# A change to a kernel

A Trainium2 kernel in Tile for eight cores. Each change is traced through the code before it is run; then its result is given, and at the end why.

## The inputs

From the reference program:

~~~python
D_MODEL = 1024
BATCH = 1
SEQ = 1024
DEPTH = 1
CHUNK = 64
Q_BLOCK = 128
SB_HEAD_DIM = 64
SB_HEADS = D_MODEL // 128
SB_WIDTH = SB_HEADS * SB_HEAD_DIM
SSM_WIDTH = D_MODEL // 2
SSM_GROUP = 16
SSM_GROUPS = SSM_WIDTH // SSM_GROUP
SSM_STATE = 64
N_MEM = 256
XA_HEADS = 4
XA_HEAD_DIM = D_MODEL // XA_HEADS
D_FF = 11 * D_MODEL // 4
CONV_WIDTH = 3
RMS_EPS = 1e-6
IN_WIDTH = 3 * SB_WIDTH + SSM_WIDTH + 2 * D_MODEL
kernel_name = "hybrid_stickbreak_s5_memxattn_convffn"
_drawn_inputs = setup_float32
def setup_float32(seed: int = 0) -> dict:
    key = jax.random.key(0)
    ks = jax.random.split(key, 32)
    L, D, G, P, C = DEPTH, D_MODEL, SSM_GROUPS, SSM_STATE, SSM_GROUP
    gain = lambda k: 1.0 + _normal(k, (L, D), 0.05)
    return {
        "x": _normal(ks[0], (BATCH, SEQ, D), 1.0),
        "mem": _normal(ks[1], (BATCH, N_MEM, D), 1.0),
        "norm_mix_pre": gain(ks[2]),
        "norm_mix_post": gain(ks[3]),
        "w_in": _normal(ks[4], (L, D, IN_WIDTH), D ** -0.5),
        "b_gate": _normal(ks[5], (L, 2 * D), 0.01),
        "ssm_a_re": -0.5 + _normal(ks[6], (L, G, P), 0.01),
        "ssm_a_im": jnp.pi * jnp.arange(P, dtype=jnp.float32)[None, None, :] + _normal(ks[7], (L, G, P), 0.01),
        "ssm_log_dt": jax.random.uniform(ks[8], (L, G), jnp.float32, math.log(1e-3), math.log(1e-1)),
        "ssm_b_re": _normal(ks[9], (L, G, P, C), (2 * C) ** -0.5),
        "ssm_b_im": _normal(ks[10], (L, G, P, C), (2 * C) ** -0.5),
        "ssm_c_re": _normal(ks[11], (L, G, C, P), (2 * P) ** -0.5),
        "ssm_c_im": _normal(ks[12], (L, G, C, P), (2 * P) ** -0.5),
        "ssm_d": _normal(ks[13], (L, SSM_WIDTH), 1.0),
        "ssm_w_glu": _normal(ks[14], (L, SSM_WIDTH, SSM_WIDTH), SSM_WIDTH ** -0.5),
        "ssm_b_glu": _normal(ks[15], (L, SSM_WIDTH), 0.01),
        "w_branch_attn": _normal(ks[16], (L, SB_WIDTH, D), SB_WIDTH ** -0.5),
        "w_branch_ssm": _normal(ks[17], (L, SSM_WIDTH, D), SSM_WIDTH ** -0.5),
        "w_out": _normal(ks[18], (L, D, D), D ** -0.5),
        "norm_xa_pre": gain(ks[19]),
        "norm_xa_post": gain(ks[20]),
        "norm_mem": gain(ks[21]),
        "xa_wq": _normal(ks[22], (L, D, D), D ** -0.5),
        "xa_wk": _normal(ks[23], (L, D, D), D ** -0.5),
        "xa_wv": _normal(ks[24], (L, D, D), D ** -0.5),
        "xa_wo": _normal(ks[25], (L, D, D), D ** -0.5),
        "norm_ffn_pre": gain(ks[26]),
        "norm_ffn_post": gain(ks[27]),
        "ffn_w_up": _normal(ks[28], (L, D, 2 * D_FF), D ** -0.5),
        "ffn_conv_w": _normal(ks[29], (L, CONV_WIDTH, 2 * D_FF), CONV_WIDTH ** -0.5),
        "ffn_conv_b": _normal(ks[30], (L, 2 * D_FF), 0.01),
        "ffn_w_down": _normal(ks[31], (L, D_FF, D), D_FF ** -0.5),
    }
def setup_float32(seed=0):
    import zlib
    import numpy as np
    out = dict(_drawn_inputs(seed))
    spreads = {}
    factors = {'b_gate': 8.0,
     'ssm_a_re': 64.0,
     'ssm_b_re': 3.708,
     'ssm_b_im': 3.676,
     'ssm_c_re': 3.647,
     'ssm_c_im': 3.682,
     'ssm_b_glu': 33.472,
     'ffn_conv_b': 7.978}
    for name, (base, spread) in spreads.items():
        noise = np.random.default_rng([zlib.crc32(name.encode()), seed]).standard_normal(out[name].shape)
        drawn = base * np.exp(spread * noise) if base else spread * noise
        out[name] = __import__('jax').numpy.asarray(drawn.astype(out[name].dtype))
    for name, factor in factors.items():
        out[name] = (out[name] * factor).astype(out[name].dtype)
    return out
def setup_inputs():
    return {k: jnp.asarray(v).astype(jnp.bfloat16) for k, v in setup_float32(0).items()}
~~~

## The kernel

This version passes the check below. Parts that the changes do not touch are left out, as marked.

~~~python
import numpy as np
import ml_dtypes
from concourse import mybir
import concourse.bass as bass
from concourse.libnrt import PhysicalAddress
from concourse.replica_groups import get_dma_mask_from_physical, logical_to_physical_core_id
AF = mybir.ActivationFunctionType
OP = mybir.AluOpType
BF = mybir.dt.bfloat16
F32 = mybir.dt.float32
AX = mybir.AxisListType
G8 = [list(range(8))]
EPS = 1e-6
MAGIC = 12582912.0
TWO_PI = 6.2831845
NT = 50 + 258
ARMS = 256
def input_shard_spec():
    a8 = ("core_a", "core_b", "hbm")
    ab = ("core_a", "core_b")
    return {
        "mem": (None, "hbm", None),
# ... lines 23 to 35 left out
    }
def _bf16_consts():
    ident = np.eye(128, dtype=np.float32)
    kk = np.arange(128)[:, None]
    cc = np.arange(128)[None, :]
    negtri = -(kk >= cc).astype(np.float32)
    negones = -np.ones((128, 128), np.float32)
    mask = np.where(kk >= cc, -30000.0, 0.0).astype(np.float32)
    return np.concatenate([ident, negtri, negones, mask], axis=1).astype(ml_dtypes.bfloat16)
def _f32_consts():
    top = (np.arange(128) < 64)[:, None]
    offs = [(0.0, -0.25), (0.25, 0.0), (0.5, 0.25), (0.25, 0.5), (0.5, 0.75), (0.75, 0.0)]
# ... lines 48 to 58 left out
def kernel(tc, ins, outs):
    nc = tc.nc
    V, A, PE, GP, SP = nc.vector, nc.scalar, nc.tensor, nc.gpsimd, nc.sync
    cb_d = nc.inline_tensor(_bf16_consts(), "cbf")
    cf_d = nc.inline_tensor(_f32_consts(), "cf32")
    nC = 50 + 50 + 129
    K = 1024
    zones = {"misc": [0, 25 * K], "w": [25 * K, 84 * K], "mn": [84 * K, 116 * K],
             "work": [116 * K, 207 * K + 800], "ffn": [116 * K, 207 * K], "xr": [84 * K, 100 * K], "late": [0, 0]}
    with tc.sbuf_pool(name="S", bufs=1) as S, tc.psum_pool(name="P", bufs=1) as P:
        def T(zone, name, shape, dt=BF, at=None):
            n = 1
            for s in shape[1:]:
                n *= s
            n *= 4 if dt == F32 else 2
            n = (n + 31) // 32 * 32
            if at is None:
                at = zones[zone][0]
                zones[zone][0] += n
                assert zones[zone][0] <= zones[zone][1], (zone, name, zones[zone])
            return S.tile(list(shape), dt, name=name, offset=at)
        def MM(name="mm", shape=(128, 512), dt=F32):
            return P.tile(list(shape), dt, name=name, tag="mm", bufs=4)
        def TP(name="tp"):
            return P.tile([128, 1024], BF, name=name, tag="tp", bufs=2)
        def ACC(name="acc"):
            return P.tile([128, 512], F32, name=name, tag="acc", bufs=2)
        def mm(out, l, r, s, e):
            PE.matmul(out, l, r, start=s, stop=e)
        def xchg(dst, src, rearrange=None, repeat=None, **kw):
            with tc.collective(replica_groups=G8, shared_outs=[dst[:]], sems=1) as cc:
                (r_,) = cc.sems
                if rearrange is not None:
                    n = cc.remote_dma_broadcast_einops(kw.pop("dview", dst[:]), src, remote_sem=r_, rearrange=rearrange, **kw)
                else:
                    n = cc.remote_dma_broadcast_einops(kw.pop("dview", dst[:]), src, remote_sem=r_, repeat=repeat)
                cc.wait_inc(r_, n, acquire=[dst[:]])
        cb = T("misc", "cb", [128, 512])
        ident, negtri, negones, maskm = [cb[:, i * 128:(i + 1) * 128] for i in range(4)]
# ... lines 98 to 102 left out
        negh = T("misc", "negh", [128, 8], F32)
        bhalf = T("misc", "bhalf", [128, 8], F32)
        ss = T("misc", "ss", [128, 48], F32)
        rs = T("misc", "rs", [128, 48], F32)
# ... lines 107 to 110 left out
        gB = [T("misc", f"gB{i}", [128, 1024]) for i in range(3)]
        gates = T("misc", "gates", [128, 8, 2, 128])
        yall = T("misc", "yall", [128, 4, 128])
        oall = T("misc", "oall", [128, 4, 128])
# ... lines 115 to 118 left out
        wglp = T("w", "wglp", [128, 4, 4, 128])
        wup0 = zones["w"][0]
        sp = T("w", "sp", [128, 4608])
        sps = T("w", "sps", [128, 3584])
        oT = T("w", "oT", [64, 1024])
        wdn = T("w", "wdn", [128, 3, 1024], at=wup0)
        wup = T("w", "wup", [128, 8, 704], at=wup0 + 6144)
        mn0 = zones["mn"][0]
        Mall = T("mn", "Mall", [128, 8, 8, 128], at=mn0)
        Nall = T("mn", "Nall", [128, 8, 1024], at=mn0 + 16 * K)
        xin = T("mn", "xin", [128, 8, 1024])
        junk = T("mn", "junk", [128, 1024])
        junk2 = T("mn", "junk2", [128, 1024])
        cf = T("mn", "cf", [128, nC])
        ph = T("mn", "ph", [128, 4, NT], F32)
        mag = T("mn", "mag", [128, 4, 50], F32)
        braw = T("mn", "braw", [128, 2, 4, 16])
        craw = T("mn", "craw", [64, 4, 64])
        rows_a = T("work", "rows_a", [16, 128])
        rows_c = T("work", "rows_c", [34, 128])
        rows_b = T("work", "rows_b", [4, 768])
        hT = T("work", "hT", [128, 8, 1024])
        wi = T("work", "wi", [128, 8, 4, 64])
        wg = T("work", "wg", [128, 8, 2, 128])
        dtl = T("work", "dtl", [128, 4])
        memt = T("mn", "memt", [128, 1024])
        zones["late"] = [zones["work"][0], zones["work"][0] + 16 * K]
        wq = T("work", "wq", [128, 8, 256])
        wk = T("work", "wk", [128, 8, 256])
        wv = T("work", "wv", [128, 8, 256])
        wo = T("work", "wo", [128, 2, 1024])
        kT = T("work", "kTv", [128, 4, 128])
        def rowsrc(ap):
            return ap.rearrange("(r c) -> r c", c=128)
        w_in = ins["w_in"][0].rearrange("(k p) n -> p k n", p=128)
# ... lines 154 to 156 left out
        A.dma_start(out=rows_a[8:12, :].rearrange("g (h p) -> g h p", h=2), in_=ins["ssm_a_re"][0].unsqueeze(1).to_broadcast([4, 2, 64]))
        A.dma_start(out=rows_a[12:16, :].rearrange("g (h p) -> g h p", h=2), in_=ins["ssm_a_im"][0].unsqueeze(1).to_broadcast([4, 2, 64]))
        A.dma_start(out=dtl[:], in_=ins["ssm_log_dt"][0:1, :].to_broadcast([128, 4]))
        A.dma_start(out=rows_a[0:8, :], in_=rowsrc(ins["norm_mix_pre"][0]))
        GP.dma_start(out=cb[:], in_=cb_d[:])
        GP.dma_start(out=cf[:], in_=cf_d[:])
        GP.memset(negh[:], -0.5)
        GP.memset(rows_b[:], 0.0)
        pid = SP.partition_id()
        for j in range(4):
            SP.dma_start(out=wi[:, :, j, :], in_=w_in[:, :, bass.ds(pid * 64 + 512 * j, 64)])
        SP.dma_start(out=braw[0:64, 0], in_=ins["ssm_b_re"][0].rearrange("g p c -> p g c"))
        SP.dma_start(out=braw[0:64, 1], in_=ins["ssm_b_im"][0].rearrange("g p c -> p g c"))
        SP.dma_start(out=craw[:, 0:2, :], in_=ins["ssm_c_re"][0].rearrange("g c p -> (g c) p").unsqueeze(1).to_broadcast([64, 2, 64]))
        SP.dma_start(out=craw[:, 2:4, :], in_=ins["ssm_c_im"][0].rearrange("g c p -> (g c) p").unsqueeze(1).to_broadcast([64, 2, 64]))
        SP.dma_start(out=rows_c[30:34, :].rearrange("g (s c) -> g s c", c=16), in_=ins["ssm_d"][0].rearrange("(g c) -> g c", c=16).unsqueeze(1).to_broadcast([4, 8, 16]))
        SP.dma_start(out=rows_c[0:8, :], in_=rowsrc(ins["norm_xa_pre"][0]))
        SP.dma_start(out=rows_c[8:16, :], in_=rowsrc(ins["norm_mem"][0]))
        SP.dma_start(out=rows_c[16:24, :], in_=rowsrc(ins["norm_ffn_pre"][0]))
        SP.dma_start(out=memt[:], in_=ins["mem"][0])
        for w_, nm in ((wk, "xa_wk"), (wv, "xa_wv"), (wq, "xa_wq")):
            SP.dma_start(out=w_[:], in_=ins[nm][0].rearrange("(k p) n -> p k n", p=128))
        SP.dma_start(out=wo[:], in_=ins["xa_wo"][0].rearrange("(k p) n -> p k n", p=128))
        SP.dma_start(out=rows_c[24:28, :].rearrange("k (r a) -> k r a", a=16), in_=ins["ssm_b_glu"][0].rearrange("(r k a) -> k r a", k=4, a=16))
        SP.dma_start(out=rows_c[28:30, :], in_=ins["b_gate"][0].rearrange("(s n) -> s n", s=2)[:, bass.ds(pid * 128, 128)])
        for s in range(2):
            SP.dma_start(out=wg[:, :, s, :], in_=w_in[:, :, bass.ds(pid * 128 + 2048 + 1024 * s, 128)])
        for (w_, nm) in ((wglu, "ssm_w_glu"), (wbs, "w_branch_ssm"), (wba, "w_branch_attn")):
# ... lines 185 to 189 left out
        SP.dma_start(out=wout[:], in_=ins["w_out"][0].rearrange("(k p) n -> p k n", p=128))
# ... lines 191 to 194 left out
        for gv in range(2):
            c0 = 2816 * gv
            SP.dma_start(out=rows_b[0:3, 384 * gv:384 * gv + 352], in_=cws[:, bass.ds(pid * 352 + c0, 352)])
            SP.dma_start(out=rows_b[3:4, 384 * gv:384 * gv + 352], in_=cbs[:, bass.ds(pid * 352 + c0, 352)])
        def rstd(dst, src, eps=EPS):
            V.tensor_scalar(src, src, 1.0 / 1024, eps, OP.mult, OP.add)
            GP.tensor_tensor(dst, src, negh[:, 0:1], OP.pow)
        with tc.manual_schedule(engines={mybir.EngineType.Activation}):
# ... lines 203 to 207 left out
            def xnorm(i):
                xi = xin[:, i, :]
                if i in (0, 2, 4, 5, 7):
                    A.activation(junk[:], xi, AF.Square, accum_out=ss[:, i:i + 1])
                else:
                    V.tensor_tensor_reduce(junk2[:], xi, xi, 1.0, 0.0, OP.mult, OP.add, ss[:, i:i + 1])
                rstd(rs[:, i:i + 1], ss[:, i:i + 1])
                V.tensor_scalar(xi, xi, rs[:, i:i + 1], None, OP.mult)
            def xtrans(g):
                for kp in range(4):
                    tp = TP()
                    tpv = tp[:].rearrange("p (b t) -> p b t", b=2)
                    for b in range(2):
                        for i in range(4):
                            PE.transpose(tpv[:, b, i * 128:(i + 1) * 128],
                                         xin[:, 4 * g + i, (2 * kp + b) * 128:(2 * kp + b + 1) * 128], ident)
                    for b in range(2):
                        k = 2 * kp + b
                        dst = hT[:, k, g * 512:(g + 1) * 512]
                        if b == 0:
                            A.activation(dst, tpv[:, b, :], AF.Copy, scale=g_mix[:, k:k + 1])
                        else:
                            V.tensor_scalar(dst, tpv[:, b, :], g_mix[:, k:k + 1], None, OP.mult)
            for i in range(8):
                xnorm(i)
            xtrans(0)
            dt, lr, fr, f8, r8, tm, den, wre, wim, t2, cre1, cim1 = [small[:, 4 * i:4 * i + 4] for i in range(12)]
# ... lines 235 to 264 left out
            QT = T("work", "QT", [128, 1024])
            KT = T("work", "KT", [128, 1024])
# ... lines 267 to 281 left out
            for c in range(2):
                for kb in range(4 * c + 3, -1, -1):
# ... lines 284 to 286 left out
                    order.append((c, kb))
            def zmm(ps, c, kb, w, stop):
                q0 = (c + 1) * 512 - w
                diag = kb >= 4 * c
                mm(ps[:, 0:w], KT[:, kb * 128:(kb + 1) * 128], QT[:, q0:q0 + w], True, stop and not diag)
                if diag:
                    mm(ps[:, 0:128], ident, maskm, False, stop)
# ... lines 294 to 364 left out
            V.tensor_scalar(cr[64:128], ct[64:128, 1], -1.0, None, OP.mult)
            def outer2(E, a_, b_, dst, ca, ia, cb_, ib):
                tav4 = a_[:].rearrange("p (g m c) -> p g m c", g=4, m=8)
                tbv4 = b_[:].rearrange("p (g m c) -> p g m c", g=4, m=8)
                for (tv, c__, ti) in ((tav4, ca, ia), (tbv4, cb_, ib)):
                    E.tensor_tensor(tv, c__.unsqueeze(2).to_broadcast([128, 4, 8, 16]),
                                    tx[:, :, 8 * ti:8 * ti + 8].unsqueeze(3).to_broadcast([128, 4, 8, 16]), OP.mult)
                E.tensor_tensor(dst, tav4, tbv4, OP.add)
# ... lines 373 to 427 left out
            V.tensor_tensor(ta[:], ysb[:], ysb[:], OP.mult)
            V.tensor_scalar(ta[:], ta[:], 4 * 0.044715, 1.0, OP.mult, OP.add)
            V.tensor_tensor(ta[:], ta[:], ysb[:], OP.mult)
            rstd(rs[:, 8:9], ss[:, 8:9])
            V.tensor_scalar(memt[:], memt[:], rs[:, 8:9], None, OP.mult)
            mT = T("xr", "mT", [128, 8, 128])
            tp = TP()
            for k in range(8):
                PE.transpose(tp[:, k * 128:(k + 1) * 128], memt[:, k * 128:(k + 1) * 128], ident)
            V.tensor_tensor(mT[:], tp[:].rearrange("p (k t) -> p k t", k=8), g_mem.unsqueeze(2).to_broadcast([128, 8, 128]), OP.mult)
            for kt in range(4):
                GP.tensor_copy(wglp[:, kt].rearrange("p k (r a) -> p k r a", a=16), wglu[:, kt, :].rearrange("p (r k a) -> p k r a", k=4, a=16))
            graw = T("xr", "graw", [128, 2, 1024])
            gsb = T("work", "gsb", [128, 8, 2, 128])
            for s in range(2):
                for g in range(2):
                    ps = MM("gps")
                    for k in range(8):
                        mm(ps[:], wg[:, k, s, :], hT[:, k, g * 512:(g + 1) * 512], k == 0, k == 7)
                    A.activation(graw[:, s, g * 512:(g + 1) * 512], ps[:], AF.Identity, scale=0.5, bias=bhalf[:, 4 + s:5 + s])
            wt = [T("xr", f"wt{i}", [128, 512]) for i in range(2)]
            yg = T("xr", "yg", [128, 8, 4, 16])
            yT = T("xr", "yT", [64, 1024])
            pat = dict(rearrange="R (k a) (S f) -> S R a k f", sizes=dict(a=16))
            oTv = oT[:].rearrange("p (r h i) -> p h r i", h=2, i=64)
            for c in range(2):
                oacc = ACC("oacc")
                for n_, kb in enumerate(range(0, 4 * c + 4)):
                    off_, w = spo[c, kb]
                    ps = MM("z2")
                    zmm(ps, c, kb, w, False)
                    last = (c, kb) not in sso
# ... lines 460 to 467 left out
                if c == 0:
                    for s in range(2):
                        A.activation(gsb[:, :, s, :].rearrange("p r (h i) -> p h r i", h=2),
                                     graw[:, s, :].rearrange("p (h r i) -> p h r i", h=2, i=64), AF.Tanh)
                    xchg(gates, gsb[:].rearrange("p r s i -> p (r s i)"), rearrange="R p (S f) -> S p R f",
                         dview=gates[:].rearrange("p r s i -> p r (s i)"))
                    A.activation(tb[:], ta[:], AF.Tanh, scale=2 * 0.7978845608028654)
                    for g in range(4):
                        gsl_ = slice(g * 128, (g + 1) * 128)
                        V.scalar_tensor_tensor(yg[:, :, g, :], tb[:, gsl_].rearrange("p (t c) -> p t c", t=8), 1.0,
                                               ysb[:, gsl_].rearrange("p (t c) -> p t c", t=8), OP.add, OP.mult)
                    tp = TP()
                    for q in range(4):
                        PE.transpose(tp[:, q * 128:(q + 1) * 128], yg[:, 2 * q:2 * q + 2].rearrange("p t g c -> p (t g c)"), ident)
                    yv = yT[:].rearrange("p (r h j q t) -> p h t q r j", h=2, j=8, q=4, t=2)
                    for t_ in range(2):
                        for h in range(2):
                            V.tensor_copy(yv[:, h, t_], tp[t_ * 64:t_ * 64 + 64, 0:512].rearrange("p (q h r j) -> p h q r j", q=4, h=2, j=8)[:, h])
                    xchg(yall, yT[:], dview=yall[:].rearrange_multi_partition("(r a) k f -> r a k f", a=16), **pat)
            xchg(oall, oT[:], dview=oall[:].rearrange_multi_partition("(r a) k f -> r a k f", a=16), **pat)
            ps = MM("kv")
            for i, w_ in enumerate((wk, wv)):
                for e in range(2):
                    o = ps[:, (2 * i + e) * 128:(2 * i + e + 1) * 128]
                    for k in range(8):
                        mm(o, w_[:, k, e * 128:(e + 1) * 128], mT[:, k, :], k == 0, k == 7)
            V.tensor_copy(kT[:].rearrange("p a b -> p (a b)"), ps[:])
            wqT = T("xr", "wqT", [128, 2, 8, 128])
            for e in range(2):
                tp = TP()
                for k in range(8):
                    PE.transpose(tp[:, k * 128:(k + 1) * 128], wq[:, k, e * 128:(e + 1) * 128], ident)
                V.tensor_copy(wqT[:, e].rearrange("p k d -> p (k d)"), tp[:])
            msl = T("work", "msl", [128, 8, 128])
            nsl = T("work", "nsl", [128, 1024])
            V.tensor_scalar(small[:, 52:60], g_xa, 1.0 / 16, None, OP.mult)
            for h in range(2):
                ps = MM("msl")
                for k4 in range(4):
                    k = 4 * h + k4
                    o = ps[:, k4 * 128:(k4 + 1) * 128]
                    mm(o, wqT[:, 0, k, :], kT[:, 0, :], True, False)
                    mm(o, wqT[:, 1, k, :], kT[:, 1, :], False, True)
                V.tensor_tensor(msl[:, 4 * h:4 * h + 4, :], ps[:].rearrange("p (k t) -> p k t", k=4),
                                small[:, 52 + 4 * h:56 + 4 * h].unsqueeze(2).to_broadcast([128, 4, 128]), OP.mult)
            for h in range(2):
                ps = MM("nsl")
                mm(ps[:], kT[:, 2, :], wo[:, 0, h * 512:(h + 1) * 512], True, False)
                mm(ps[:], kT[:, 3, :], wo[:, 1, h * 512:(h + 1) * 512], False, True)
                V.tensor_copy(nsl[:, h * 512:(h + 1) * 512], ps[:])
            mn_cc = tc.collective(replica_groups=G8, shared_outs=[Mall[:], Nall[:]], sems=2)
            cc_mn = mn_cc.__enter__()
            n_m = cc_mn.remote_dma_broadcast_einops(Mall[:].rearrange("p r k m -> p r (k m)"), msl[:].rearrange("p k m -> p (k m)"), remote_sem=cc_mn.sems[0], repeat="R p f -> S p R f")
            n_n = cc_mn.remote_dma_broadcast_einops(Nall[:], nsl[:], remote_sem=cc_mn.sems[1], repeat="R p f -> S p R f")
            for gv in range(2):
                SP.dma_start(out=wup[:, :, gv * 352:gv * 352 + 352],
                             in_=ins["ffn_w_up"][0].rearrange("(k p) n -> p k n", p=128)[:, :, bass.ds(pid * 352 + 2816 * gv, 352)])
            SP.dma_start(out=wdn[:, 0:2, :], in_=ins["ffn_w_down"][0, 0:256].rearrange("(k p) n -> p k n", p=128))
            SP.dma_start(out=wdn[0:96, 2, :], in_=ins["ffn_w_down"][0, 256:352])
            tp = TP()
            for b in range(6):
                PE.transpose(tp[:, 4 * b:4 * b + 4], rows_b[:, b * 128:(b + 1) * 128], ident[0:4, 0:4])
# ... lines 530 to 532 left out
            yh = T(fz, "yh", [128, 4, 128])
            osm = T(fz, "osm", [128, 4, 128])
            mgs = T(fz, "mgs", [128, 8, 128])
            mga = T(fz, "mga", [128, 8, 128])
            V.tensor_scalar(yh[:], yall[:], 0.5, None, OP.mult)
            ps = MM("glu")
            for b in range(4):
                for kt in range(4):
                    mm(ps[:, b * 128:(b + 1) * 128], wglp[:, kt, b, :], yall[:, kt, :], kt == 0, kt == 3)
            for b in range(4):
                A.activation(th[:, b, :], ps[:, b * 128:(b + 1) * 128], AF.Tanh, scale=0.5, bias=bhalf[:, b:b + 1])
            V.scalar_tensor_tensor(osm[:].rearrange("p a b -> p (a b)"), th[:].rearrange("p a b -> p (a b)"), 1.0,
                                   yh[:].rearrange("p a b -> p (a b)"), OP.add, OP.mult)
            for (w_, src, dst, s) in ((wbs, osm, mgs, 1), (wba, oall, mga, 0)):
                for h in range(2):
                    ps = MM("br")
                    for b in range(4):
                        for kt in range(4):
# ... lines 551 to 557 left out
            gf = [T(fz, f"gf{i}", [128, 512]) for i in range(2)]
            def half(t, h):
                return t[:, h * 512:(h + 1) * 512]
            def tree(s4, t2, rows, n, eps, dst):
                if n == 4:
                    V.tensor_tensor(t2[rows, 0:1], s4[rows, 0:1], s4[rows, 1:2], OP.add)
                    V.tensor_scalar(t2[rows, 1:2], s4[rows, 2:3], t2[rows, 0:1], eps, OP.add, OP.add)
                else:
                    V.tensor_scalar(t2[rows, 1:2], s4[rows, 0:1], eps, None, OP.add)
                V.tensor_tensor(s4[rows, n - 1:n], s4[rows, n - 1:n], t2[rows, 1:2], OP.add)
                GP.tensor_tensor(dst, s4[rows, n - 1:n], negh[rows, 0:1], OP.pow)
            def post(accp, res, gb, dst, si, rows=slice(0, 128), eps=EPS):
                s4, t2 = ss[:, si:si + 4], ss[:, si + 4:si + 6]
                for q in range(4):
                    h, o = divmod(q, 2)
                    A.activation(jk[h][rows, o * 256:o * 256 + 256], accp[q][rows, 0:256], AF.Square, scale=1.0 / 32, accum_out=s4[rows, q:q + 1])
                    V.tensor_tensor(gf[h][rows, o * 256:o * 256 + 256], accp[q][rows, 0:256], gb[rows, q * 256:(q + 1) * 256], OP.mult)
                r_ = rs[rows, si:si + 1]
                tree(s4, t2, rows, 4, eps, r_)
                for h in range(2):
                    V.scalar_tensor_tensor(dst[rows, h * 512:(h + 1) * 512], gf[h][rows, :], r_, res[rows, h * 512:(h + 1) * 512], OP.mult, OP.add)
            ALL = slice(0, 128)
            def presq(xn, si):
                s4, t2 = ss[:, si:si + 4], ss[:, si + 4:si + 6]
                for h in range(2):
                    A.activation(jk[h][:], half(xn, h), AF.Square, scale=1.0 / 32, accum_out=s4[:, h:h + 1])
                tree(s4, t2, ALL, 2, EPS, rs[:, si:si + 1])
                return rs[:, si:si + 1]
            macc = [MM("macc") for q in range(4)]
            for q in range(4):
                for k in range(8):
                    mm(macc[q][:, 0:256], mga[:, k, :], wout[:, k, q * 256:(q + 1) * 256], k == 0, k == 7)
            post(macc, xown, gB[0], x1, 10, eps=4 * EPS)
            h2T = T(fz, "h2T", [128, 8, 128])
            tp = TP()
            for k in range(8):
                PE.transpose(tp[:, k * 128:(k + 1) * 128], x1[:, k * 128:(k + 1) * 128], ident)
                if k == 3:
                    A.activation(h2T[:, 0:4, :].rearrange("p k t -> p (k t)"), tp[:, 0:512], AF.Copy)
            V.tensor_copy(h2T[:, 4:8, :].rearrange("p k t -> p (k t)"), tp[:, 512:1024])
            rs2 = presq(x1, 16)
            cc_mn.wait_inc(cc_mn.sems[0], n_m, acquire=[Mall[:]])
            pexp = T(fz, "pexp", [128, 8, 128])
            pT = T(fz, "pT", [128, 8, 128])
            nmx, nb, sm = sm2[:, 0:4], sm2[:, 4:8], sm2[:, 8:12]
            for hh_ in range(2):
# ... lines 604 to 621 left out
                V.tensor_copy(pT[:, 4 * hh_:4 * hh_ + 4, :].rearrange("p a b -> p (a b)"), tp[:, 0:512])
            cc_mn.wait_inc(cc_mn.sems[1], n_n, acquire=[Nall[:]])
            mn_cc.__exit__(None, None, None)
            xacc = [MM("xacc") for q in range(4)]
            for q in range(4):
                for k in range(8):
                    mm(xacc[q][:, 0:256], pT[:, k, :], Nall[:, k, q * 256:(q + 1) * 256], k == 0, k == 7)
            post(xacc, x1, gB[1], x2, 22)
            rs3 = presq(x2, 28)
            h3h = T(fz, "h3h", [128, 1024])
            h3T = [T(fz, f"h3T{j}", [128, 2, 128]) for j in range(4)]
            h3a = [T(fz, f"h3a{j}", [128, 8, 2, 128]) for j in range(4)]
            for h in range(2):
                V.tensor_scalar(half(h3h, h), half(x2, h), rs3, None, OP.mult)
            for j in range(4):
                if j % 2 == 0:
                    tp = TP()
                for e in range(2):
                    k = 2 * j + e
                    PE.transpose(tp[:, (k % 4) * 128:(k % 4 + 1) * 128], h3h[:, k * 128:(k + 1) * 128], ident)
                    tv = tp[:, (k % 4) * 128:(k % 4 + 1) * 128]
                    if e == 0:
                        V.tensor_scalar(h3T[j][:, e, :], tv, g_ffn[:, k:k + 1], None, OP.mult)
                    else:
                        A.activation(h3T[j][:, e, :], tv, AF.Copy, scale=g_ffn[:, k:k + 1])
            with tc.collective(replica_groups=G8, shared_outs=[h3a[j][:] for j in range(4)], sems=4) as cc:
                ns = []
                for j in range(4):
                    ns.append(cc.remote_dma_broadcast_einops(h3a[j][:].rearrange("p r e t -> p r (e t)"), h3T[j][:].rearrange("p e t -> p (e t)"),
                                                             remote_sem=cc.sems[j], repeat="R p f -> S p R f"))
                for j in range(4):
                    cc.wait_inc(cc.sems[j], ns[j], acquire=[h3a[j][:]])
            rowsb = [128, 128, 96]
            U = [T(fz, f"U{b}", [128, 1026]) for b in range(6)]
            act = T(fz, "act", [128, 3, 1024])
            cc_ = [T(fz, f"cc{b}", [128, 512]) for b in range(6)]
            t1_ = [T(fz, f"t1{b}", [128, 512]) for b in range(2)]
            t0_ = [T(fz, f"t0{b}", [128, 512]) for b in range(2)]
            for b in range(6):
                GP.memset(U[b][:, 0:2], 0.0)
            bo = [0, 1, 2, 3, 4, 5]
            def wcol(b):
                gv, j = divmod(b, 3)
                return gv * 352 + j * 128, rowsb[j]
            for h in range(2):
                pss = {}
# ... lines 668 to 674 left out
                for n_, b in enumerate(bo):
# ... lines 676 to 681 left out
                    p_ = pss[b][0:m, :]
                    def wc(t):
                        return cw[0:m, 4 * b + t:4 * b + t + 1]
                    u_ = U[b]
# ... lines 686 to 693 left out
                    if 1 <= n_ <= 3:
                        cg = cc_[n_ - 1][0:rowsb[n_ - 1], :]
                        A.activation(cg, cg, AF.Gelu_apprx_tanh)
                    if gv == 1:
                        V.tensor_tensor(act[0:m, j, 512 * h:512 * h + 512], cc_[j][0:m, :], cc, OP.mult)
            og = T("ffn", "og", [128, 8, 1024], at=mn0)
            GP.memset(og[:], 0.0)
            fin = T("ffn", "fin", [128, 1024])
            part = [[T(fz, f"pt{h}{q}", [128, 8, 4, 64]) for q in range(2)] for h in range(2)]
            recv = [[T("ffn", f"rc{h}{q}", [128, 8, 4, 64], at=mn0 + 16 * K + (2 * h + q) * 4 * K) for q in range(2)] for h in range(2)]
            def down(h, q):
                for b4 in range(4):
                    b = 4 * q + b4
                    ps = MM("dn") if h == 0 else ACC("dn")
                    for j in range(3):
                        m = rowsb[j]
                        mm(ps[:], wdn[0:m, j, b * 128:(b + 1) * 128], act[0:m, j, 512 * h:512 * h + 512], j == 0, j == 2)
                    dst = part[h][q][:, :, b4, :]
                    pv = ps[:].rearrange("p (s i) -> p s i", i=64)
                    if b % 2 == 0:
                        A.activation(dst, pv, AF.Copy)
                    else:
                        V.tensor_copy(dst, pv)
            def send(cc, h, q):
                return cc.remote_dma_broadcast_einops(recv[h][q][:].rearrange("p r b i -> p r (b i)"), part[h][q][:].rearrange("p s b i -> p (s b i)"),
                                                      remote_sem=cc.sems[q], rearrange="R p (S f) -> S p R f")
            def sums(h):
                rows = slice(64 * h, 64 * h + 64)
                fa = [MM("facc") for q in range(4)]
                for q in range(2):
                    for b4 in range(4):
                        b = 4 * q + b4
                        for r in range(8):
                            mm(fa[b // 2][rows, (b % 2) * 128:(b % 2) * 128 + 128], recv[h][q][:, r, b4, :], ident, r == 0, r == 7)
                return fa
            def final(h, fa):
                post(fa, x2, gB[2], fin, 34 + 6 * h, rows=slice(64 * h, 64 * h + 64))
            def chip_phys(arm, r):
                base = arm.logical - arm.logical % 8
                return logical_to_physical_core_id(base + r, arm.node_id_4) % 128
            def gather(cc, h):
                rows = slice(64 * h, 64 * h + 64)
                for arm in tc.SwitchCoreId([mybir.EngineType.Pool], n=ARMS):
                    dst = chip_phys(arm, 0)
                    pa = PhysicalAddress.from_phys(dst, node_id=arm.node_id_4)
                    me = arm.logical % 8
                    cc.remote_dma(og[rows, me, :], fin[rows, :], remote_sem=cc.sems[h], pid=pa.pnc, routing_id=pa.rid,
                                  dma_engine_mask=get_dma_mask_from_physical(arm.pa.phys, dst))
                    if me == 0:
                        total = sum(get_dma_mask_from_physical(chip_phys(arm, r), dst).bit_count() for r in range(8))
                        cc.wait_inc(cc.sems[h], total, acquire=[og[rows]])
                SP.dma_start(out=outs[0][0, 512 * h:512 * h + 512].rearrange("(r p) n -> p r n", p=64), in_=og[rows])
            for h in range(2):
                with tc.collective(replica_groups=G8, shared_outs=[recv[h][q][:] for q in range(2)], sems=2) as cc:
                    ns = []
                    for q in range(2):
                        down(h, q)
                        ns.append(send(cc, h, q))
                        if h == 1 and q == 0:
                            fa0 = sums(0)
                        if h == 1 and q == 1:
                            final(0, fa0)
                    for q in range(2):
                        cc.wait_inc(cc.sems[q], ns[q], acquire=[recv[h][q][:]])
            with tc.collective(replica_groups=G8, shared_outs=[og[:]], sems=2) as cc:
                gather(cc, 0)
                final(1, sums(1))
                gather(cc, 1)
~~~

## The check

Each version is built for the chip and then run in the instruction-level simulator with its race detector on. The run must end, and the outputs must be finite and agree with the reference within bounds. A version can fail by a data race, a semaphore race, a deadlock, NaN or inf, wrong values, a read of memory that it has not written, or a refusal by the build. The simulator fills memory that was never written with NaN and refuses most reads of bytes that still belong to an earlier tile. Tile gives a tile its slot at its first write; tiles of one tag take their slots in the order in which the code first writes them, while other ready work may be reordered; a deadlock over slots is found when the kernel is built.

## Change 1, to the kernel above

~~~diff
--- before.py
+++ after.py
@@ -64,7 +64,7 @@
     nC = 50 + 50 + 129
     K = 1024
     zones = {"misc": [0, 25 * K], "w": [25 * K, 84 * K], "mn": [84 * K, 116 * K],
-             "work": [116 * K, 207 * K + 800], "ffn": [116 * K, 207 * K], "xr": [84 * K, 100 * K], "late": [0, 0]}
+             "work": [116 * K, 207 * K + 800], "ffn": [116 * K + 11264, 207 * K], "xr": [84 * K, 100 * K], "late": [0, 0]}
     with tc.sbuf_pool(name="S", bufs=1) as S, tc.psum_pool(name="P", bufs=1) as P:
         def T(zone, name, shape, dt=BF, at=None):
             n = 1
@@ -85,6 +85,10 @@
             return P.tile([128, 512], F32, name=name, tag="acc", bufs=2)
         def mm(out, l, r, s, e):
             PE.matmul(out, l, r, start=s, stop=e)
+        def fill(n, src):
+            ps = ACC("warm")
+            for i in range(n):
+                mm(ps[:], src[:, 0:128], src[:, 0:512], True, True)
         def xchg(dst, src, rearrange=None, repeat=None, **kw):
             with tc.collective(replica_groups=G8, shared_outs=[dst[:]], sems=1) as cc:
                 (r_,) = cc.sems
@@ -122,7 +126,6 @@
         sps = T("w", "sps", [128, 3584])
         oT = T("w", "oT", [64, 1024])
         wdn = T("w", "wdn", [128, 3, 1024], at=wup0)
-        wup = T("w", "wup", [128, 8, 704], at=wup0 + 6144)
         mn0 = zones["mn"][0]
         Mall = T("mn", "Mall", [128, 8, 8, 128], at=mn0)
         Nall = T("mn", "Nall", [128, 8, 1024], at=mn0 + 16 * K)
@@ -134,10 +137,12 @@
         mag = T("mn", "mag", [128, 4, 50], F32)
         braw = T("mn", "braw", [128, 2, 4, 16])
         craw = T("mn", "craw", [64, 4, 64])
+        work0 = zones["work"][0]
+        hT = T("work", "hT", [128, 8, 1024])
+        wup = T("work", "wup", [128, 8, 704], at=work0)
         rows_a = T("work", "rows_a", [16, 128])
         rows_c = T("work", "rows_c", [34, 128])
         rows_b = T("work", "rows_b", [4, 768])
-        hT = T("work", "hT", [128, 8, 1024])
         wi = T("work", "wi", [128, 8, 4, 64])
         wg = T("work", "wg", [128, 8, 2, 128])
         dtl = T("work", "dtl", [128, 4])
@@ -208,10 +213,11 @@
             def xnorm(i):
                 xi = xin[:, i, :]
                 if i in (0, 2, 4, 5, 7):
-                    A.activation(junk[:], xi, AF.Square, accum_out=ss[:, i:i + 1])
+                    A.activation(junk[:], xi, AF.Square, scale=1.0 / 32, accum_out=ss[:, i:i + 1])
                 else:
-                    V.tensor_tensor_reduce(junk2[:], xi, xi, 1.0, 0.0, OP.mult, OP.add, ss[:, i:i + 1])
-                rstd(rs[:, i:i + 1], ss[:, i:i + 1])
+                    V.tensor_tensor_reduce(junk2[:], xi, xi, 1.0 / 1024, 0.0, OP.mult, OP.add, ss[:, i:i + 1])
+                GP.tensor_scalar(ss[:, i:i + 1], ss[:, i:i + 1], EPS, None, OP.add)
+                GP.tensor_tensor(rs[:, i:i + 1], ss[:, i:i + 1], negh[:, 0:1], OP.pow)
                 V.tensor_scalar(xi, xi, rs[:, i:i + 1], None, OP.mult)
             def xtrans(g):
                 for kp in range(4):
@@ -228,6 +234,7 @@
                             A.activation(dst, tpv[:, b, :], AF.Copy, scale=g_mix[:, k:k + 1])
                         else:
                             V.tensor_scalar(dst, tpv[:, b, :], g_mix[:, k:k + 1], None, OP.mult)
+            fill(40, cb[:])
             for i in range(8):
                 xnorm(i)
             xtrans(0)
@@ -445,10 +452,15 @@
                     for k in range(8):
                         mm(ps[:], wg[:, k, s, :], hT[:, k, g * 512:(g + 1) * 512], k == 0, k == 7)
                     A.activation(graw[:, s, g * 512:(g + 1) * 512], ps[:], AF.Identity, scale=0.5, bias=bhalf[:, 4 + s:5 + s])
+            for gv in range(2):
+                SP.dma_start(out=wup[:, :, gv * 352:gv * 352 + 352],
+                             in_=ins["ffn_w_up"][0].rearrange("(k p) n -> p k n", p=128)[:, :, bass.ds(pid * 352 + 2816 * gv, 352)])
             wt = [T("xr", f"wt{i}", [128, 512]) for i in range(2)]
             yg = T("xr", "yg", [128, 8, 4, 16])
             yT = T("xr", "yT", [64, 1024])
             pat = dict(rearrange="R (k a) (S f) -> S R a k f", sizes=dict(a=16))
+            gyo = tc.collective(replica_groups=G8, shared_outs=[gates[:], yall[:], oall[:]], sems=3)
+            cc = gyo.__enter__()
             oTv = oT[:].rearrange("p (r h i) -> p h r i", h=2, i=64)
             for c in range(2):
                 oacc = ACC("oacc")
@@ -469,8 +481,8 @@
                     for s in range(2):
                         A.activation(gsb[:, :, s, :].rearrange("p r (h i) -> p h r i", h=2),
                                      graw[:, s, :].rearrange("p (h r i) -> p h r i", h=2, i=64), AF.Tanh)
-                    xchg(gates, gsb[:].rearrange("p r s i -> p (r s i)"), rearrange="R p (S f) -> S p R f",
-                         dview=gates[:].rearrange("p r s i -> p r (s i)"))
+                    n_g = cc.remote_dma_broadcast_einops(gates[:].rearrange("p r s i -> p r (s i)"), gsb[:].rearrange("p r s i -> p (r s i)"),
+                                                         remote_sem=cc.sems[0], rearrange="R p (S f) -> S p R f")
                     A.activation(tb[:], ta[:], AF.Tanh, scale=2 * 0.7978845608028654)
                     for g in range(4):
                         gsl_ = slice(g * 128, (g + 1) * 128)
@@ -483,21 +495,26 @@
                     for t_ in range(2):
                         for h in range(2):
                             V.tensor_copy(yv[:, h, t_], tp[t_ * 64:t_ * 64 + 64, 0:512].rearrange("p (q h r j) -> p h q r j", q=4, h=2, j=8)[:, h])
-                    xchg(yall, yT[:], dview=yall[:].rearrange_multi_partition("(r a) k f -> r a k f", a=16), **pat)
-            xchg(oall, oT[:], dview=oall[:].rearrange_multi_partition("(r a) k f -> r a k f", a=16), **pat)
-            ps = MM("kv")
-            for i, w_ in enumerate((wk, wv)):
-                for e in range(2):
-                    o = ps[:, (2 * i + e) * 128:(2 * i + e + 1) * 128]
-                    for k in range(8):
-                        mm(o, w_[:, k, e * 128:(e + 1) * 128], mT[:, k, :], k == 0, k == 7)
-            V.tensor_copy(kT[:].rearrange("p a b -> p (a b)"), ps[:])
+                    n_y = cc.remote_dma_broadcast_einops(yall[:].rearrange_multi_partition("(r a) k f -> r a k f", a=16), yT[:], remote_sem=cc.sems[1], **pat)
+            n_o = cc.remote_dma_broadcast_einops(oall[:].rearrange_multi_partition("(r a) k f -> r a k f", a=16), oT[:], remote_sem=cc.sems[2], **pat)
+            cc.wait_inc(cc.sems[1], n_y, acquire=[yall[:]])
+            cc.wait_inc(cc.sems[0], n_g, acquire=[gates[:]])
+            cc.wait_inc(cc.sems[2], n_o, acquire=[oall[:]])
+            gyo.__exit__(None, None, None)
             wqT = T("xr", "wqT", [128, 2, 8, 128])
             for e in range(2):
                 tp = TP()
                 for k in range(8):
                     PE.transpose(tp[:, k * 128:(k + 1) * 128], wq[:, k, e * 128:(e + 1) * 128], ident)
                 V.tensor_copy(wqT[:, e].rearrange("p k d -> p (k d)"), tp[:])
+            def kv(i, w_):
+                ps = MM("kv")
+                for e in range(2):
+                    o = ps[:, e * 128:(e + 1) * 128]
+                    for k in range(8):
+                        mm(o, w_[:, k, e * 128:(e + 1) * 128], mT[:, k, :], k == 0, k == 7)
+                V.tensor_copy(kT[:, 2 * i:2 * i + 2].rearrange("p a b -> p (a b)"), ps[:, 0:256])
+            kv(0, wk)
             msl = T("work", "msl", [128, 8, 128])
             nsl = T("work", "nsl", [128, 1024])
             V.tensor_scalar(small[:, 52:60], g_xa, 1.0 / 16, None, OP.mult)
@@ -510,18 +527,9 @@
                     mm(o, wqT[:, 1, k, :], kT[:, 1, :], False, True)
                 V.tensor_tensor(msl[:, 4 * h:4 * h + 4, :], ps[:].rearrange("p (k t) -> p k t", k=4),
                                 small[:, 52 + 4 * h:56 + 4 * h].unsqueeze(2).to_broadcast([128, 4, 128]), OP.mult)
-            for h in range(2):
-                ps = MM("nsl")
-                mm(ps[:], kT[:, 2, :], wo[:, 0, h * 512:(h + 1) * 512], True, False)
-                mm(ps[:], kT[:, 3, :], wo[:, 1, h * 512:(h + 1) * 512], False, True)
-                V.tensor_copy(nsl[:, h * 512:(h + 1) * 512], ps[:])
             mn_cc = tc.collective(replica_groups=G8, shared_outs=[Mall[:], Nall[:]], sems=2)
             cc_mn = mn_cc.__enter__()
             n_m = cc_mn.remote_dma_broadcast_einops(Mall[:].rearrange("p r k m -> p r (k m)"), msl[:].rearrange("p k m -> p (k m)"), remote_sem=cc_mn.sems[0], repeat="R p f -> S p R f")
-            n_n = cc_mn.remote_dma_broadcast_einops(Nall[:], nsl[:], remote_sem=cc_mn.sems[1], repeat="R p f -> S p R f")
-            for gv in range(2):
-                SP.dma_start(out=wup[:, :, gv * 352:gv * 352 + 352],
-                             in_=ins["ffn_w_up"][0].rearrange("(k p) n -> p k n", p=128)[:, :, bass.ds(pid * 352 + 2816 * gv, 352)])
             SP.dma_start(out=wdn[:, 0:2, :], in_=ins["ffn_w_down"][0, 0:256].rearrange("(k p) n -> p k n", p=128))
             SP.dma_start(out=wdn[0:96, 2, :], in_=ins["ffn_w_down"][0, 256:352])
             tp = TP()
@@ -539,8 +547,17 @@
             for b in range(4):
                 for kt in range(4):
                     mm(ps[:, b * 128:(b + 1) * 128], wglp[:, kt, b, :], yall[:, kt, :], kt == 0, kt == 3)
+            kv(1, wv)
+            for h in range(2):
+                ps = MM("nsl")
+                mm(ps[:], kT[:, 2, :], wo[:, 0, h * 512:(h + 1) * 512], True, False)
+                mm(ps[:], kT[:, 3, :], wo[:, 1, h * 512:(h + 1) * 512], False, True)
+                V.tensor_copy(nsl[:, h * 512:(h + 1) * 512], ps[:])
+            n_n = cc_mn.remote_dma_broadcast_einops(Nall[:], nsl[:], remote_sem=cc_mn.sems[1], repeat="R p f -> S p R f")
             for b in range(4):
                 A.activation(th[:, b, :], ps[:, b * 128:(b + 1) * 128], AF.Tanh, scale=0.5, bias=bhalf[:, b:b + 1])
+            for k in range(8):
+                A.activation(wup[:, k, :], wup[:, k, :], AF.Copy, scale=g_ffn[:, k:k + 1])
             V.scalar_tensor_tensor(osm[:].rearrange("p a b -> p (a b)"), th[:].rearrange("p a b -> p (a b)"), 1.0,
                                    yh[:].rearrange("p a b -> p (a b)"), OP.add, OP.mult)
             for (w_, src, dst, s) in ((wbs, osm, mgs, 1), (wba, oall, mga, 0)):
@@ -587,6 +604,7 @@
             for q in range(4):
                 for k in range(8):
                     mm(macc[q][:, 0:256], mga[:, k, :], wout[:, k, q * 256:(q + 1) * 256], k == 0, k == 7)
+            fill(7, mga[:].rearrange("p k t -> p (k t)"))
             post(macc, xown, gB[0], x1, 10, eps=4 * EPS)
             h2T = T(fz, "h2T", [128, 8, 128])
             tp = TP()
@@ -626,6 +644,7 @@
             for q in range(4):
                 for k in range(8):
                     mm(xacc[q][:, 0:256], pT[:, k, :], Nall[:, k, q * 256:(q + 1) * 256], k == 0, k == 7)
+            fill(14, pT[:].rearrange("p k t -> p (k t)"))
             post(xacc, x1, gB[1], x2, 22)
             rs3 = presq(x2, 28)
             h3h = T(fz, "h3h", [128, 1024])
@@ -633,17 +652,15 @@
             h3a = [T(fz, f"h3a{j}", [128, 8, 2, 128]) for j in range(4)]
             for h in range(2):
                 V.tensor_scalar(half(h3h, h), half(x2, h), rs3, None, OP.mult)
-            for j in range(4):
-                if j % 2 == 0:
-                    tp = TP()
-                for e in range(2):
-                    k = 2 * j + e
+                tp = TP()
+                for k in range(4 * h, 4 * h + 4):
                     PE.transpose(tp[:, (k % 4) * 128:(k % 4 + 1) * 128], h3h[:, k * 128:(k + 1) * 128], ident)
-                    tv = tp[:, (k % 4) * 128:(k % 4 + 1) * 128]
-                    if e == 0:
-                        V.tensor_scalar(h3T[j][:, e, :], tv, g_ffn[:, k:k + 1], None, OP.mult)
+                for j in range(2):
+                    if h == 0:
+                        V.tensor_copy(h3T[j][:].rearrange("p e t -> p (e t)"), tp[:, j * 256:j * 256 + 256])
                     else:
-                        A.activation(h3T[j][:, e, :], tv, AF.Copy, scale=g_ffn[:, k:k + 1])
+                        A.activation(h3T[2 + j][:].rearrange("p e t -> p (e t)"), tp[:, j * 256:j * 256 + 256], AF.Copy)
+            fill(6, h3h[:])
             with tc.collective(replica_groups=G8, shared_outs=[h3a[j][:] for j in range(4)], sems=4) as cc:
                 ns = []
                 for j in range(4):
@@ -658,7 +675,7 @@
             t1_ = [T(fz, f"t1{b}", [128, 512]) for b in range(2)]
             t0_ = [T(fz, f"t0{b}", [128, 512]) for b in range(2)]
             for b in range(6):
-                GP.memset(U[b][:, 0:2], 0.0)
+                A.activation(U[b][:, 0:2], ident[:, 0:2], AF.Copy, scale=0.0)
             bo = [0, 1, 2, 3, 4, 5]
             def wcol(b):
                 gv, j = divmod(b, 3)
@@ -697,9 +714,8 @@
                     if gv == 1:
                         V.tensor_tensor(act[0:m, j, 512 * h:512 * h + 512], cc_[j][0:m, :], cc, OP.mult)
             og = T("ffn", "og", [128, 8, 1024], at=mn0)
-            GP.memset(og[:], 0.0)
             fin = T("ffn", "fin", [128, 1024])
-            part = [[T(fz, f"pt{h}{q}", [128, 8, 4, 64]) for q in range(2)] for h in range(2)]
+            part = [[T(fz, f"pt{h}{q}", [128, 8, 4, 64], at=None if (h, q) == (1, 1) else wup0 + 6144 + (2 * h + q) * 4096) for q in range(2)] for h in range(2)]
             recv = [[T("ffn", f"rc{h}{q}", [128, 8, 4, 64], at=mn0 + 16 * K + (2 * h + q) * 4 * K) for q in range(2)] for h in range(2)]
             def down(h, q):
                 for b4 in range(4):
@@ -716,7 +732,7 @@
                         V.tensor_copy(dst, pv)
             def send(cc, h, q):
                 return cc.remote_dma_broadcast_einops(recv[h][q][:].rearrange("p r b i -> p r (b i)"), part[h][q][:].rearrange("p s b i -> p (s b i)"),
-                                                      remote_sem=cc.sems[q], rearrange="R p (S f) -> S p R f")
+                                                      remote_sem=cc.sems[2 * h + q], rearrange="R p (S f) -> S p R f")
             def sums(h):
                 rows = slice(64 * h, 64 * h + 64)
                 fa = [MM("facc") for q in range(4)]
@@ -737,25 +753,26 @@
                     dst = chip_phys(arm, 0)
                     pa = PhysicalAddress.from_phys(dst, node_id=arm.node_id_4)
                     me = arm.logical % 8
-                    cc.remote_dma(og[rows, me, :], fin[rows, :], remote_sem=cc.sems[h], pid=pa.pnc, routing_id=pa.rid,
+                    cc.remote_dma(og[rows, me, :], fin[rows, :], remote_sem=cc.sems[4 + h], pid=pa.pnc, routing_id=pa.rid,
                                   dma_engine_mask=get_dma_mask_from_physical(arm.pa.phys, dst))
                     if me == 0:
                         total = sum(get_dma_mask_from_physical(chip_phys(arm, r), dst).bit_count() for r in range(8))
-                        cc.wait_inc(cc.sems[h], total, acquire=[og[rows]])
+                        cc.wait_inc(cc.sems[4 + h], total, acquire=[og[rows]])
                 SP.dma_start(out=outs[0][0, 512 * h:512 * h + 512].rearrange("(r p) n -> p r n", p=64), in_=og[rows])
-            for h in range(2):
-                with tc.collective(replica_groups=G8, shared_outs=[recv[h][q][:] for q in range(2)], sems=2) as cc:
-                    ns = []
-                    for q in range(2):
-                        down(h, q)
-                        ns.append(send(cc, h, q))
-                        if h == 1 and q == 0:
-                            fa0 = sums(0)
-                        if h == 1 and q == 1:
-                            final(0, fa0)
-                    for q in range(2):
-                        cc.wait_inc(cc.sems[q], ns[q], acquire=[recv[h][q][:]])
-            with tc.collective(replica_groups=G8, shared_outs=[og[:]], sems=2) as cc:
+            with tc.collective(replica_groups=G8, shared_outs=[recv[h][q][:] for h in range(2) for q in range(2)] + [og[:]], sems=6) as cc:
+                ns = {}
+                for q in range(2):
+                    down(0, q)
+                    ns[0, q] = send(cc, 0, q)
+                down(1, 0)
+                ns[1, 0] = send(cc, 1, 0)
+                for q in range(2):
+                    cc.wait_inc(cc.sems[q], ns[0, q], acquire=[recv[0][q][:]])
+                final(0, sums(0))
+                down(1, 1)
+                ns[1, 1] = send(cc, 1, 1)
                 gather(cc, 0)
+                for q in range(2):
+                    cc.wait_inc(cc.sems[2 + q], ns[1, q], acquire=[recv[1][q][:]])
                 final(1, sums(1))
                 gather(cc, 1)
~~~

### Trace

1. Hunks in order.
 - `zones["ffn"]` starts 11264 bytes later.
 - `fill` writes an ACC tile (tag `acc`, 2 slots).
 - `wup` leaves zone `w` for `at=work0`, and `hT` becomes the first `work` tile.
 - `xnorm` scales its sums by 1/1024 and adds EPS on GP.
 - `fill(40, cb)` is added.
 - The `wup` DMA moves up to just after the `graw` loop.
 - The three `xchg` calls become one collective `gyo` with 3 semaphores.
 - `kv` becomes a function. `kv(0, wk)` stays before `msl`; `kv(1, wv)`, the `nsl` block and the `n_n` send move between the `glu` matmuls and the `th` activations.
 - `wup` is scaled in place by `g_ffn`, and `h3T` loses that factor.
 - Fills of 7, 14 and 6 are added.
 - The `U` memset becomes an ACT copy with scale 0.
 - The `og` memset goes.
 - Three `part` tiles move to `wup0+6144`.
 - The tail becomes one collective with 6 semaphores.

2. Space. Does the shifted `ffn` zone still fit? It loses 11264 bytes. Three `part` tiles of 8·4·64·2 = 4096 bytes leave it, which is 12288. The net need falls by 1024, so it fits if it fitted before. The moved parts span `wup0+6144` to `wup0+18432`. `sp` (9216), `sps` (7168) and `oT` (2048) total 18432 from `wup0`, so the end matches. Those tiles are last used long before `down`.

3. `work` zone offsets: hT 0–16384, rows_a –16640, rows_c –16896, rows_b –18432, wi –22528, wg –26624, dtl –26656, wq –30752, wk –34848, wv –38944, wo –43040, kT –44064. `wup` takes 0–11264, inside `hT`. The last printed read of `hT` is `mm(ps[:], wg[:, k, s, :], hT[...]...)`, and the DMA into `wup` comes after it in the code. Does a tile in `fz` land on `wv` or `wo` before their later reads? Lines 530–532 are left out; if `fz` is `ffn` and only `th` (1024) comes first, then th, yh and osm run to 14336 and mgs and mga to 18432. None of these reaches 34848.

4. `fill(40, cb[:])`: operands [128,128] and [128,512], output one bank, every call start and stop. `fill(7)`, `fill(14)` and `fill(6)` take 1024-column sources. Nobody reads the tile, and its slot frees after the matmuls. Banks are 4 + 2 + 2 = 8, as before.

5. `xnorm`: Square with scale 1/32 sums x²/1024. The other branch passes 1/1024 in the place of the old multiplier 1.0. GP then adds EPS and takes the power with `negh` = -0.5. All operands are in SBUF, and each Q7 core works on its own partitions. The value agrees with the old `rstd`.

6. `gyo`: semaphores 0, 1 and 2 carry gates, yall and oall. Each has one send and one wait with its own count (`n_g`, `n_y`, `n_o`). Exit follows the three waits. No two sends share a semaphore, so this closes.

7. `kv(1, wv)` reads `mT` after `mn_cc` is entered. `mT` is the first `xr` tile, bytes 84K to 86K, and `Mall` sits at `mn0` = 84K. Can a peer's `n_m` write destroy `mT` before `kv(1)` reads it? `Mall` is a shared output, so it needs its bytes free first, and `mT` is released after its last accessor, the `kv(1)` matmuls. Does `kv(1)` wait for `Mall`? It needs `mT`, `wv` and an MM slot; the MM tiles before it are msl, msl and glu, and glu needs only `yall` and `wglp`. PE work can run ahead while the collective waits, so no cycle appears in the printed lines. How the builder orders this fixed-offset pair is not printed, so some risk of a refusal or hang remains.

8. The names around `glu`. The code reads `ps = MM("glu")`, then 16 matmuls into `ps`, then `kv(1, wv)`. Inside `kv`, `ps` is local to that function, so the outer name survives the call. Then comes `for h in range(2): ps = MM("nsl")`, in the body of `kernel` itself, where it rebinds the outer name. Trip h=0 gives an nsl tile with `wo` columns 0–511. Trip h=1 gives another with columns 512–1023, copied to `nsl[:, 512:1024]`.

9. Next: `A.activation(th[:, b, :], ps[:, b * 128:(b + 1) * 128], AF.Tanh, scale=0.5, bias=bhalf[:, b:b + 1])`. Is `ps` still the GLU tile? No line between restores it. For b = 0, 1, 3 the columns read are 0–127, 128–255 and 384–511 of the h=1 `nsl` product. That bank is written on all 128 partitions and 512 columns, and matmul-to-ACT order is tracked, so there is no NaN, unwritten read or race. The `glu` tile is never read.

10. Effect. `th` becomes tanh(0.5·(V·wo slice) + bias) instead of tanh(0.5·(w_glu·y) + bias). `osm = (th + 1)·yh` is the gated SSM branch, so its gate is unrelated to the right one on every core. `mgs`, `mga`, `macc` and `x1` carry it on. The post-norm rescales each token's vector but does not remove a wrong direction. The output stays finite and is wrong.

11. `wup[:, k, :]` is scaled by `g_ffn[:, k:k+1]`: row k·128+p matches partition p, so moving the gain off `h3T` is equivalent. `h3T` for h=0 takes j = 0, 1 from tp columns 0–255 and 256–511; h=1 fills 2 and 3. The k order is kept.

12. `U[b][:, 0:2]` gets 0·ident, which is finite zero.

13. `og` without the memset. `SP.dma_start(out=outs[0]..., in_=og[rows])` stands outside the arms, so every core runs it, yet every remote write targets `chip_phys(arm, 0)`. On cores 1–7 no printed line writes `og`. Those bytes hold `Mall`'s finite data, so no NaN follows. Whether the simulator refuses the read depends on whether `shared_outs` containing `og[:]` hands the bytes over on each core. The printed lines do not settle that; this is a real competing fault (G).

14. Tail semaphores: `send` uses 2h+q = 0..3 and `gather` 4 and 5, six in all. `send(1,1)` precedes `gather(cc, 0)`, so core 0's wait on Pool holds back no send. Waits on 0 and 1 come before `final(0, sums(0))`, and on 2 and 3 before `sums(1)`. No cycle.

15. Weighing. The rebound `ps` of steps 8–10 is certain on every schedule and gives finite wrong values. The unwritten `og` on cores 1–7 would stop the run earlier if it is refused, but that rests on how ownership passes with `shared_outs`. The `mT`/`Mall` overlap is possible trouble only. The forecast is wrong values.

Verdict before the run: it gives wrong values (chance of passing: 3 in 100).

### Result

The version read memory that it had not written, or went out of bounds.

~~~text
concourse.bass_interp.WorkerFailure: Worker process crashed during simulation: 2 (exit code 1), 3 (exit code 1), 4 (exit code 1), 5 (exit code 1), 6 (exit code 1), 7 (exit code 1), 8 (exit code 1)
Worker 2 raised RuntimeError: Attempt to read data for sbuf tensor og_1618 (id: 130) accessed memory that's potentially conflicting with
- Mall_129 (line 79, id: 34)
(The other workers' errors are in this exception's `raised`, and on stderr.)
~~~

## Trying a fix

Step 13: workers 2 to 8 fail, likely cores 1 to 7. Worker 2 reads `og_1618` (id 130) over `Mall_129` (line 79, id 34). A repair must write `og` before the collective, since the output DMA runs everywhere. Steps 8–9's rebound `ps` gets its own name too.

~~~diff
--- before.py
+++ after.py
@@ -550,8 +550,8 @@
             kv(1, wv)
             for h in range(2):
-                ps = MM("nsl")
-                mm(ps[:], kT[:, 2, :], wo[:, 0, h * 512:(h + 1) * 512], True, False)
-                mm(ps[:], kT[:, 3, :], wo[:, 1, h * 512:(h + 1) * 512], False, True)
-                V.tensor_copy(nsl[:, h * 512:(h + 1) * 512], ps[:])
+                pn = MM("nsl")
+                mm(pn[:], kT[:, 2, :], wo[:, 0, h * 512:(h + 1) * 512], True, False)
+                mm(pn[:], kT[:, 3, :], wo[:, 1, h * 512:(h + 1) * 512], False, True)
+                V.tensor_copy(nsl[:, h * 512:(h + 1) * 512], pn[:])
             n_n = cc_mn.remote_dma_broadcast_einops(Nall[:], nsl[:], remote_sem=cc_mn.sems[1], repeat="R p f -> S p R f")
             for b in range(4):
@@ -715,4 +715,5 @@
                         V.tensor_tensor(act[0:m, j, 512 * h:512 * h + 512], cc_[j][0:m, :], cc, OP.mult)
             og = T("ffn", "og", [128, 8, 1024], at=mn0)
+            GP.memset(og[:], 0.0)
             fin = T("ffn", "fin", [128, 1024])
             part = [[T(fz, f"pt{h}{q}", [128, 8, 4, 64], at=None if (h, q) == (1, 1) else wup0 + 6144 + (2 * h + q) * 4096) for q in range(2)] for h in range(2)]
~~~

The memset gives `og` its bytes on every core after the last use of `Mall` and before the collective lets peers write. `th` again reads the GLU product. That tile now lives across one `kv` and two `nsl` tiles, which makes four, the exact count of MM slots; none of the three waits for `th`. The left-out lines and the merged tail could still hide a race, but the failed run had already reached the final reads. Chance of passing: 84 in 100.

The patched version passed the check.

The run confirms both edits together; neither was tested alone, and the patched version was not run on a chip. The `og` memset cures the refused read and gives up only the change's removal of that line. "A repair must write `og`" is stricter than the rule: if the other cores' `outs[0]` is not needed, the output DMA could instead be kept off cores 1–7. That would need more than moving the line, because the arms are opened for Pool only and the DMA is issued from SP, and it was not run. That the workers are cores 1–7 stays likely.

## Why change 1 failed

The rule is the check's own: most reads of bytes that still belong to an earlier tile are refused, here that of the output DMA. Before the change, `GP.memset(og[:], 0.0)` gave `og` its bytes on every core. The `wait_inc` in the arm for `me == 0` only orders later accesses by a count and writes no byte.

For the second fault the rule is Python's: a name assigned in a loop of `kernel` itself keeps its last value. Before the change no tile was made between `ps = MM("glu")` and its readers.

A chip would send old `Mall` bytes to `outs[0]` on cores 1 to 7 (not run); whether anything uses those outputs is not printed.

The trace in hindsight. Step 13 reached the place, but closed with "The printed lines do not settle that". It treated ownership as something `shared_outs` might hand over, and step 15 ranked above it a value fault that is judged only when the run has ended. The printed check says that a tile gets its slot at its first write and that most reads of bytes that still belong to an earlier tile are refused. Step 13 had itself found no write on cores 1–7 and `Mall` data in place, which was enough to forecast the refused read.

Step 15 rightly said that a refusal would stop the run earlier; its forecast of wrong values failed because it took over step 13's doubt.

Step 14 speaks of "core 0's wait on Pool"; this `cc.wait_inc` has no `block_collective=True`, so it executes nothing and holds no engine. Its conclusion that no send is held stands.

The rebound `ps` of steps 8 to 10 is a real second fault in the code, but its effect was not run by itself. The patched version lacks it: the loop's tile is named `pn`, so `ps` stays the GLU tile.

To carry over. When a change removes the initial fill of a buffer that remote sends reach on one core only, check on each other core who writes it before an unconditional read. A declared wait or a `shared_outs` entry writes nothing there.
